# HGRN phase: reset mask of the gate scans, depth of the output-gate ring, and when the ScalarE loads the ln/exp table set

A Trainium2 kernel in Tile, reviewed for correctness before it was run.

## The reference

~~~python
import jax
import jax.numpy as jnp
from jax import lax
import numpy as np
D_MODEL = 1024
BATCH = 1
SEQ = 1024
DEPTH = 1
EPS = 1e-6
ATTN_GROUPS = ((128, 1), (512, 4), (2048, 16))
N_GROUPS = 3
HEADS_PER_GROUP = 8
HEAD_DIM = 64
ATTN_WIDTH = HEADS_PER_GROUP * HEAD_DIM
N_ATTN_HEADS = N_GROUPS * HEADS_PER_GROUP
ATTN_QKV_COLS = N_GROUPS * 3 * ATTN_WIDTH
NUM_BUCKETS = 32
REL_MAX_DISTANCE = 1024
NEG_INF = -1e30
HG_HEADS = 8
HG_DK = D_MODEL // HG_HEADS
HG_DV = D_MODEL // HG_HEADS
HG_WIDTH = HG_HEADS * HG_DV
HG_CHUNK = 32
SPLIT_SIZES = (ATTN_QKV_COLS, ATTN_WIDTH, HG_WIDTH, HG_WIDTH, HG_WIDTH, HG_WIDTH, HG_WIDTH, D_MODEL, D_MODEL)
IN_COLS = ATTN_QKV_COLS + ATTN_WIDTH + 5 * HG_WIDTH + 2 * D_MODEL
kernel_name = "hybrid_dilated_attn_hgrn2_block"
def rms_norm(t, w):
    t32 = t.astype(jnp.float32)
    return t32 * lax.rsqrt(jnp.mean(t32 * t32, axis=-1, keepdims=True) + EPS) * w.astype(jnp.float32)
def t5_bucket(rel):
    half = NUM_BUCKETS // 2
    max_exact = half // 2
    n = np.abs(rel)
    large = max_exact + (np.log(np.maximum(n, 1) / max_exact)
                         / np.log(REL_MAX_DISTANCE / max_exact) * (half - max_exact)).astype(np.int32)
    large = np.minimum(large, half - 1)
    return np.where(rel > 0, half, 0) + np.where(n < max_exact, n, large)
def dilated_window_attention(q, k, v, bias_table, window, dilation):
    B, S, H, Dh = q.shape
    side = (window // 2) // dilation
    blk = side
    L = S // dilation
    nb = -(-L // blk)
    Lp = nb * blk
    def to_blocks(t):
        t = t.reshape(B, L, dilation, H, Dh)
        t = jnp.pad(t, ((0, 0), (0, Lp - L), (0, 0), (0, 0), (0, 0)))
        return t.reshape(B, nb, blk, dilation, H, Dh)
    def with_halo(t):
        tp = jnp.pad(t, ((0, 0), (1, 1), (0, 0), (0, 0), (0, 0), (0, 0)))
        return jnp.concatenate([tp[:, :-2], tp[:, 1:-1], tp[:, 2:]], axis=2)
    def from_blocks(t):
        t = t.reshape((B, Lp) + t.shape[3:])[:, :L]
        return t.reshape((B, S) + t.shape[3:])
    qb = to_blocks(q) * (HEAD_DIM ** -0.5)
    kh = with_halo(to_blocks(k))
    vh = with_halo(to_blocks(v))
    i_idx = np.arange(blk)[:, None]
    j_idx = np.arange(3 * blk)[None, :]
    rel = j_idx - blk - i_idx
    bias = jnp.transpose(bias_table[t5_bucket(rel * dilation)], (2, 0, 1))
    t_key = np.arange(nb)[:, None, None] * blk - blk + j_idx[None]
    valid = (np.abs(rel)[None] <= side) & (t_key >= 0) & (t_key < L)
    s = jnp.einsum('bnqrhd,bnkrhd->bnrhqk', qb, kh) + bias
    s = jnp.where(valid[None, :, None, None], s, NEG_INF)
    m = jnp.max(s, axis=-1, keepdims=True)
    p = jnp.exp(s - m)
    den = jnp.transpose(jnp.sum(p, axis=-1), (0, 1, 4, 2, 3))
    o = jnp.einsum('bnrhqk,bnkrhd->bnqrhd', p, vh) / den[..., None]
    m = jnp.transpose(m[..., 0], (0, 1, 4, 2, 3))
    return from_blocks(o), from_blocks(m), from_blocks(den)
def gla_chunk_scan(q, k, v, log_f):
    B, T, H, DK = q.shape
    DV = v.shape[-1]
    N = T // HG_CHUNK
    def chunks(t):
        return t.reshape(B, N, HG_CHUNK, H, t.shape[-1]).transpose(1, 0, 3, 2, 4)
    qc, kc, vc, gc = chunks(q), chunks(k), chunks(v), chunks(log_f)
    b = jnp.cumsum(gc, axis=3)
    b_last = b[:, :, :, -1, :]
    q_t = qc * jnp.exp(b)
    k_t = kc * jnp.exp(-b)
    k_s = kc * jnp.exp(b_last[:, :, :, None, :] - b)
    lower = jnp.tril(jnp.ones((HG_CHUNK, HG_CHUNK), dtype=bool))
    a = jnp.where(lower, jnp.einsum('nbhik,nbhjk->nbhij', q_t, k_t), 0.0)
    o_intra = jnp.einsum('nbhij,nbhjv->nbhiv', a, vc)
    def step(state, xs):
        q_n, k_n, v_n, dec_n = xs
        o_n = jnp.einsum('bhik,bhkv->bhiv', q_n, state)
        state = dec_n[..., None] * state + jnp.einsum('bhik,bhiv->bhkv', k_n, v_n)
        return state, o_n
    s0 = jnp.zeros((B, H, DK, DV), jnp.float32)
    _, o_inter = lax.scan(step, s0, (q_t, k_s, vc, jnp.exp(b_last)))
    o = o_intra + o_inter
    return o.transpose(1, 0, 3, 2, 4).reshape(B, T, H, DV)
def hgrn2_scan(q, i, z_f, lb):
    f = lb + (1.0 - lb) * jax.nn.sigmoid(z_f)
    return gla_chunk_scan(q, 1.0 - f, i, jnp.log(f))
def setup_inputs(seed: int = 0) -> dict:
    key = jax.random.key(seed)
    ks = jax.random.split(key, 12)
    f32 = jnp.float32
    nrm = jax.random.normal
    return {
        "x": nrm(ks[0], (BATCH, SEQ, D_MODEL), f32),
        "norm_w": 1.0 + 0.02 * nrm(ks[1], (DEPTH, D_MODEL), f32),
        "w_in": nrm(ks[2], (DEPTH, D_MODEL, IN_COLS), f32) * D_MODEL ** -0.5,
        "q_norm_w": 1.0 + 0.02 * nrm(ks[3], (DEPTH, N_GROUPS, HEAD_DIM), f32),
        "k_norm_w": 1.0 + 0.02 * nrm(ks[4], (DEPTH, N_GROUPS, HEAD_DIM), f32),
        "rel_bias": 0.5 * nrm(ks[5], (NUM_BUCKETS, N_ATTN_HEADS), f32),
        "lb_fwd": 0.1 * nrm(ks[6], (DEPTH + 1, HG_HEADS * HG_DK), f32),
        "lb_bwd": 0.1 * nrm(ks[7], (DEPTH + 1, HG_HEADS * HG_DK), f32),
        "hg_norm_w": 1.0 + 0.02 * nrm(ks[8], (DEPTH, HG_DV), f32),
        "w_proj_a": nrm(ks[9], (DEPTH, ATTN_WIDTH, D_MODEL), f32) * ATTN_WIDTH ** -0.5,
        "w_proj_b": nrm(ks[10], (DEPTH, HG_WIDTH, D_MODEL), f32) * HG_WIDTH ** -0.5,
        "w_out": nrm(ks[11], (DEPTH, D_MODEL, D_MODEL), f32) * D_MODEL ** -0.5,
    }
def reference(x, norm_w, w_in, q_norm_w, k_norm_w, rel_bias, lb_fwd, lb_bwd, hg_norm_w,
              w_proj_a, w_proj_b, w_out):
    f32 = jnp.float32
    B, S, _ = x.shape
    split_points = np.cumsum(SPLIT_SIZES)[:-1].tolist()
    lb_f_all = jnp.cumsum(jax.nn.softmax(lb_fwd.astype(f32), axis=0), axis=0)
    lb_b_all = jnp.cumsum(jax.nn.softmax(lb_bwd.astype(f32), axis=0), axis=0)
    bias_tab = rel_bias.astype(f32)
    h_res = x.astype(f32)
    for layer in range(DEPTH):
        h = rms_norm(h_res, norm_w[layer])
        z = jnp.einsum('bsd,dc->bsc', h, w_in[layer].astype(f32))
        qkv_a, g_a, q_b, zf_fwd, zf_bwd, i_b, g_b, zgate_a, zgate_b = jnp.split(z, split_points, axis=-1)
        qkv_a = qkv_a.reshape(B, S, N_GROUPS, 3, HEADS_PER_GROUP, HEAD_DIM)
        outs, maxes, dens = [], [], []
        for g, (window, dilation) in enumerate(ATTN_GROUPS):
            q = rms_norm(qkv_a[:, :, g, 0], q_norm_w[layer, g])
            k = rms_norm(qkv_a[:, :, g, 1], k_norm_w[layer, g])
            v = qkv_a[:, :, g, 2]
            o_g, m_g, d_g = dilated_window_attention(
                q, k, v, bias_tab[:, g * HEADS_PER_GROUP:(g + 1) * HEADS_PER_GROUP], window, dilation)
            outs.append(o_g)
            maxes.append(m_g)
            dens.append(d_g)
        m_all = jnp.stack(maxes)
        wts = jnp.stack(dens) * jnp.exp(m_all - jnp.max(m_all, axis=0, keepdims=True))
        o_a = jnp.sum(wts[..., None] * jnp.stack(outs), axis=0) / jnp.sum(wts, axis=0)[..., None]
        y_a = jnp.einsum('bsc,cd->bsd', o_a.reshape(B, S, ATTN_WIDTH) * jax.nn.silu(g_a),
                         w_proj_a[layer].astype(f32))
        q_b = q_b.reshape(B, S, HG_HEADS, HG_DK)
        i_b = i_b.reshape(B, S, HG_HEADS, HG_DV)
        zf_fwd = zf_fwd.reshape(B, S, HG_HEADS, HG_DK)
        zf_bwd = zf_bwd.reshape(B, S, HG_HEADS, HG_DK)
        lb_f = lb_f_all[layer].reshape(HG_HEADS, HG_DK)
        lb_b = lb_b_all[layer].reshape(HG_HEADS, HG_DK)
        o_fwd = hgrn2_scan(q_b, i_b, zf_fwd, lb_f)
        o_bwd = jnp.flip(hgrn2_scan(jnp.flip(q_b, 1), jnp.flip(i_b, 1), jnp.flip(zf_bwd, 1), lb_b), 1)
        o_b = rms_norm(o_fwd + o_bwd, hg_norm_w[layer]) * jax.nn.silu(g_b.reshape(B, S, HG_HEADS, HG_DV))
        y_b = jnp.einsum('bsc,cd->bsd', o_b.reshape(B, S, HG_WIDTH), w_proj_b[layer].astype(f32))
        merged = jax.nn.sigmoid(zgate_a) * y_a + jax.nn.sigmoid(zgate_b) * y_b
        h_res = h_res + jnp.einsum('bsd,de->bse', merged, w_out[layer].astype(f32))
    return h_res.astype(x.dtype)
_drawn_inputs = setup_inputs
def setup_inputs(seed=0):
    import zlib
    import numpy as np
    out = dict(_drawn_inputs(seed))
    spreads = {}
    factors = {'norm_w': 3.82,
     'q_norm_w': 8.0,
     'k_norm_w': 8.0,
     'rel_bias': 3.989,
     'lb_fwd': 2.969,
     'lb_bwd': 2.939,
     'hg_norm_w': 8.0}
    for name, (base, spread) in spreads.items():
        noise = np.random.default_rng([zlib.crc32(name.encode()), seed]).standard_normal(out[name].shape)
        drawn = base * np.exp(spread * noise) if base else spread * noise
        out[name] = jnp.asarray(drawn.astype(out[name].dtype))
    for name, factor in factors.items():
        out[name] = (out[name] * factor).astype(out[name].dtype)
    return out
~~~

## The kernel before

This version passed the check below.

Parts that the change does not touch are left out, as marked.

~~~python
import heapq
from contextlib import ExitStack
import concourse.bass as bass
import concourse.tile as tile
from concourse import mybir
from concourse._compat import with_exitstack
F32 = mybir.dt.float32
F32R = mybir.dt.float32r
I32 = mybir.dt.int32
BF = mybir.dt.bfloat16
AF = mybir.ActivationFunctionType
OP = mybir.AluOpType
PSUM = bass.MemoryType.PSUM
SB = bass.MemoryType.SB
DRAM = bass.MemoryType.DRAM
S = 1024
D = 1024
EPS = 1e-6
NEG = -1e30
TABW = 384
WARM = 12
RING = 9
RAWS = 4
LEAD = 4
TAIL, LATE = 4, 4
EARLY = 8
QRAW, SPARE = 6, 7
LOWS = ("T2", "T4")
SQ, EA = 2, 6
VR, PT = 16, 7
# ... lines 31 to 47 left out
ALL = ((0, 128, 0, 1 << 30),)
# ... lines 49 to 86 left out
class Plan:
    HOP = 0.12
    def __init__(self, nc):
# ... lines 90 to 93 left out
        self.w, self.r = Book(), Book()
        self.table = "exp"
        self.wide = True
        self.pe = Engine(self, nc.tensor, "pe")
# ... lines 98 to 105 left out
    def note(self, key, op, args, kw):
        if op == "preload_act_table_set":
            self.t["act"] += 1.3
            self.table = "exp" if args[0].startswith("exp") else "ln"
            return
        aps = [x for x in (*args, *kw.values()) if isinstance(x, bass.AP)]
# ... lines 112 to 136 left out
        else:
# ... lines 138 to 149 left out
            elif key == "act":
                pace = 0.09 + n / 1200.0
                need = {AF.Sigmoid: ("sig",), AF.Ln: ("ln",), AF.Exp: ("exp", "ln")}.get(args[2])
                if need and self.table not in need:
                    self.table = need[0]
                    pace += 1.28
                if kw.get("accum_out") is not None:
# ... lines 157 to 182 left out
class Builder:
    AHEAD = 1.4
    BACK = 2.5
    SLACK = 0.6
# ... lines 187 to 441 left out
class Ring:
# ... lines 443 to 450 left out
    def get(self, dtype=None, name=None):
# ... lines 452 to 454 left out
        t = self.pool.tile(self.shape, dtype or self.dtype, tag=self.tag, name=f"{name or self.tag}_{k}", bufs=self.bufs)
# ... lines 456 to 470 left out
def rsqrt(b, pool, ss, n, scale, tag):
    v_ = b.p.dve
    v = pool.tile([128, n], F32, tag=tag + "v", name=b.name("rv"), bufs=2)
    i = pool.tile([128, n], I32, tag=tag + "i", name=b.name("ri"), bufs=2)
    r = pool.tile([128, n], F32, tag=tag + "r", name=b.name("rr"), bufs=3)
    t = pool.tile([128, n], F32, tag=tag + "t", name=b.name("rt"), bufs=2)
# ... lines 477 to 486 left out
def hybrid_block(ctx, tc, a, out):
    b = Builder(ctx, tc, a)
    a_, v_, g_, t_, s_ = b.p.act, b.p.dve, b.p.pool, b.p.pe, b.p.sp
    consts = ctx.enter_context(tc.tile_pool(name="consts", bufs=1))
    wpool = ctx.enter_context(tc.tile_pool(name="wts", bufs=1))
    stg = ctx.enter_context(tc.tile_pool(name="stg", bufs=3))
    tiny = ctx.enter_context(tc.tile_pool(name="tiny", bufs=2))
    dr = ctx.enter_context(tc.tile_pool(name="scratch", bufs=1, space=DRAM))
    tiny.tile([128, 72], F32, name="tinyPad", bufs=1)
    psx = [ctx.enter_context(ExitStack())]
    def psum(n):
        psx[0].close()
        for name, tag, k in (("gps", "g", n), ("bank", "b", 8 - n)):
            pool = psx[0].enter_context(tc.tile_pool(name=b.name(name), bufs=k, space=PSUM))
# ... lines 501 to 503 left out
    hpool = hctx.enter_context(tc.tile_pool(name="hT", bufs=1, side="right"))
# ... lines 505 to 525 left out
    for k in range(6):
        blocks += qk[2 * k:2 * k + 2] + sg[k:k + 1] + ([("gb", k)] if k < 4 else [])
    blocks += [("ga", 0), ("ga", 2)]
    def block_pages(kind, *at):
        if kind == "sg":
            return (*gate_pages(*at), *gate_pages(at[0], at[1] + 1))
        if kind == "ga":
            return tuple(some(72 + 2 * at[0], 4))
        if kind == "gb":
            return tuple(_dram(wi, (100 + 20 * at[0] + 4 * k) * 65536 + 256 + 128 * col, [[512, 128], [65536, 4], [1, 128]])
                         for col in range(2) for k in range(2))
# ... lines 537 to 554 left out
    nw = consts.tile([128, 8], F32, name="nw")
    hwc = consts.tile([128, 1], F32, name="hwc")
    ident = consts.tile([128, 128], F32, name="ident")
    consts.tile([128, 48], F32, name="pad")
    eps = consts.tile([128, 1], F32, name="eps")
    half_ones = consts.tile([128, 2], F32, name="half_ones")
# ... lines 561 to 564 left out
    a_.dma_start(nw, a["norm_w"])
    a_.preload_act_table_set("exp_and_others")
    a_.dma_start(ident, a["c_ident"])
    a_.dma_start(hwc, _dram(a["hg_norm_w"], 0, [[1, 128], [1, 1]]))
    a21 = ExitStack()
    a21pool = a21.enter_context(tc.tile_pool(name="h10", bufs=1))
    hq = [{}, {}]
    for t in range(2):
        for k in range(2):
            for e in range(2):
                pool = a21pool if (t, k) == (1, 0) else hpool
                hq[e][t, k] = pool.tile([128, 4, 512], F32R, name=f"h{'hl'[e]}{t}{k}")
# ... lines 577 to 579 left out
    mst = [tiny.tile([128, 2, 8, 8], F32, name=f"mst{g}", bufs=1) for g in range(3)]
    pctx = ExitStack()
    pre = pctx.enter_context(tc.tile_pool(name="pre", bufs=1))
    warm = pre.tile([128, 128], F32, name="warm")
    v_.memset(warm, 0.0)
    ones = pre.tile([128, 128], F32, name="ones")
    g_.memset(ones, 1.0)
    A0, A1 = 64, 576
    uhi = pre.tile([128, 8, 512], F32R, name="uhi")
    ulo = pre.tile([128, 8, 512], F32R, name="ulo")
# ... lines 590 to 592 left out
    def load_x(k, d):
        xs[k, d] = v_ring.get() if k else pre.tile([128, 512], F32, name=b.name("x"))
# ... lines 595 to 604 left out
    def square(k, d, x):
# ... lines 606 to 608 left out
        sq = pre.tile([128, 512], F32, tag="sq", name=b.name("sq"), bufs=SQ)
# ... lines 610 to 622 left out
    def spread(r):
        dg = pre.tile([128, 512], F32, tag="sq", name=b.name("dg"), bufs=SQ).rearrange("p (a t) -> p a t", a=4)
# ... lines 625 to 642 left out
    tabD = dr.tile([24, TABW], F32, name="tabD")
    skewD = dr.tile([24, 128 * TABW], F32, name="skewD")
    nqk = consts.tile([128, 6], F32, name="nqk")
    rb = pre.tile([33, 24], F32, name="rb")
    g_.memset(rb[32:33, :], NEG)
    oh = pre.tile([33, 3, TABW], F32, name="oh")
    def bias_rows():
# ... lines 650 to 653 left out
    def bias_tables(p):
        g_.tensor_scalar(nqk[:, 0:3], nqk[:, 0:3], -0.125 / 128.0, None, op0=OP.mult)
        g_.tensor_scalar(nqk[:, 3:6], nqk[:, 3:6], -1.0 / 128.0, None, op0=OP.mult)
        for g in range(3):
            t = stage.get()
# ... lines 659 to 668 left out
    oD = dr.tile([3, 4, 128, S], F32, name="oD")
    stD = dr.tile([3, 2, S, 8], F32, name="stD")
    alD = dr.tile([3, 2, 8, 8, 128], F32, name="alD")
    gaD = dr.tile([4, 2, 128, 512], F32, name="gaD")
    oaD = dr.tile([4, 2, 128, 512], F32, name="oaD")
    sgD = dr.tile([2, 8, 2, 128, 512], F32, name="sgD")
    obD = dr.tile([8, 2, 128, 512], F32, name="obD")
    ibD = dr.tile([2, 8, 128, 512], F32, name="ibD")
    qD = dr.tile([EARLY, 2, 128, 512], F32, name="qD")
    gbD = dr.tile([8, 2, 128, 512], F32, name="gbD")
    vD = dr.tile([3, S, 512], F32, name="vD")
    qkD = dr.tile([3, 2, 4, 128, S], F32, name="qkD")
    h10D = dr.tile([4, 128, 512], F32, name="h10D")
    wsD = dr.tile([2, 4, 4, 128, 512], F32, name="wsD")
# ... lines 683 to 693 left out
    def weight_sums():
        dst, src, add = sums_left.pop(0)
        if add:
            g_.dma_start(dst, src, accum_op=OP.add, max_dma_last_dim=2048)
        else:
            s_.dma_start(dst, src)
# ... lines 700 to 769 left out
    uv = [pre.tile([128, 512], F32, name=f"uv{j}") for j in range(4)]
# ... lines 771 to 782 left out
    def edge(d):
        x = xs[1, d][:, 384:512]
        g_.tensor_copy(uhi[:, d, 0:128], x)
        v_.tensor_tensor(ulo[:, d, 0:128], x, uhi[:, d, 0:128].bitcast(F32), op=OP.subtract)
    def pre_b(kk):
# ... lines 788 to 830 left out
    tpool = tctx.enter_context(tc.tile_pool(name="sumtmp", bufs=1))
    tmp = b.ring(tpool, "xs", 8, [128, 512])
    spool = sctx.enter_context(tc.tile_pool(name="sums", bufs=1, side="right"))
    blk["S"] = [[spool.tile([128, 4, 512], F32R, name=f"S{k}{'hl'[e]}") for e in range(2)] for k in range(4)]
# ... lines 835 to 861 left out
    def blocks_start():
# ... lines 863 to 866 left out
        blk["p"] = p = gctx.enter_context(tc.tile_pool(name="blocks", bufs=1))
        blk["raw"] = b.ring(p, "qraw", QRAW, [128, 512])
        blk["spare"] = b.ring(p, "spare", SPARE, [128, 512])
        blk["ones"] = p.tile([128, 128], F32R, name="headones")
        blk["lo"] = b.ring(p, "nlo", 2, [128, 512], F32R)
        blk["hi"] = b.ring(p, "nhi", 2, [128, 512], F32R)
        blk["y"] = b.ring(p, "ny", 4, [128, 512])
        a_.preload_act_table_set("natural_log_exp_and_others")
        v_.tensor_copy(blk["ones"].rearrange("p (j c) -> p j c", j=2),
                       half_ones[:, :, None].to_broadcast([128, 2, 64]))
# ... lines 877 to 920 left out
    def newton(g, hv, e, half, col, z, ps, y, y2):
# ... lines 922 to 925 left out
        R = (1, 4, 8)[g]
# ... lines 927 to 951 left out
    A = {op: [[hq[e][tk][:, c] for c in range(4)] for e in range(2)]
# ... lines 953 to 955 left out
    b.BACK = 1.2
    b.run_quads(A, [{"qk": put_qk, "sg": put_sg, "ga": put_ga, "gb": put_gb}[x[0]](*x[1:]) for x in blocks],
                [blk["spare"] if x[0] == "qk" else stage for x in blocks])
    b.BACK = 2.5
    pos += 7 * len(blocks)
    att = {}
    def attention_start(now=False):
# ... lines 963 to 967 left out
        p = hctx.enter_context(tc.tile_pool(name="h10b", bufs=1, side="right"))
        psum(2)
        b.eager, b.SLACK = True, 0.25
        ap = actx.enter_context(tc.tile_pool(name="attn", bufs=1))
# ... lines 972 to 975 left out
        for e in range(2):
            hq[e][1, 0] = p.tile([128, 4, 512], F32R, name=f"hb{'hl'[e]}")
# ... lines 978 to 1005 left out
    def load_v(g, hv, i):
# ... lines 1007 to 1013 left out
        else:
            R = (4, 8)[g - 1]
# ... lines 1016 to 1018 left out
    def load_bias(g, hv):
        W = 256 if g < 2 else 128
# ... lines 1021 to 1046 left out
    def scores(g, hv, i0):
# ... lines 1048 to 1053 left out
        if g == 1:
            for u in range(2):
                g_.memset(ss[u][:, :, 192 * (1 - u):192 * (1 - u) + 64], 0.0)
        neg = tiny.tile([128, 2, 4], F32, tag="neg", name=b.name("neg"), bufs=3)
        if g < 2:
# ... lines 1059 to 1165 left out
    def merge_maybe(now=False):
# ... lines 1167 to 1173 left out
        mer["p"] = mctx.enter_context(tc.tile_pool(name="merge", bufs=1))
        mer["sel"] = sel = mer["p"].tile([16, 4, 128], F32R, name="sel")
# ... lines 1176 to 1197 left out
    def alphas():
        M = mer["p"].tile([128, 8, 8], F32, name="mM")
        v_.tensor_tensor(M, nst[0][:, 0], nst[1][:, 0], op=OP.max)
        v_.tensor_tensor(M, M, nst[2][:, 0], op=OP.max)
        den = mer["p"].tile([128, 8, 8], F32, name="mden")
        tmp = mer["p"].tile([128, 8, 8], F32, name="mtmp")
        es = []
        for g in range(3):
            e = mer["p"].tile([128, 8, 8], F32, name=f"me{g}")
# ... lines 1207 to 1213 left out
        for g in range(3):
            v_.tensor_tensor(es[g], es[g], den, op=OP.mult)
            x = mer["p"].tile([128, 2, 8, 8], F32R, name=f"mx{g}")
# ... lines 1217 to 1220 left out
    def alphas_out(es):
# ... lines 1222 to 1224 left out
        at = mer["p"].tile([128, 3, 128], F32, name="alTs")
        a_.activation(at, p[:, 0:384].rearrange("p (g t) -> p g t", g=3), AF.Copy)
        s_.dma_start(alD.rearrange("g k t h q -> (k t h) g q"), at)
        ar = mer["p"].tile([16, 3, S], F32, name="alL")
# ... lines 1229 to 1233 left out
    def al_round(ar):
        ab = mer["p"].tile([16, 3, S], F32R, name="alB")
# ... lines 1236 to 1238 left out
    def merge_load(p, half):
        ld = {}
        def og_load(g):
# ... lines 1242 to 1244 left out
            else:
                R = 4 if g == 1 else 8
                U = S // R
# ... lines 1248 to 1269 left out
    def spread_al(p, half, ld):
# ... lines 1271 to 1278 left out
        v_.tensor_tensor(nat(ld[1], 2), nat(al[2], 2), per(ld[2], 2), op=OP.mult)
        g_.tensor_tensor(ld[0], ld[0], ld[1], op=OP.add)
        v_.tensor_tensor(acc, acc, ld[0], op=OP.add)
        v_.tensor_tensor(acc, acc, ld[3], op=OP.mult)
        store(oaD[p, half], acc)
        mer["out"] = mer.get("out", 0) + 1
        for g in range(3):
            mer["og"].done(ld[g])
        mer["gal"].done(ld[3])
    def merge_start():
        for g in (1, 2):
            nst[g] = mer["p"].tile([128, 2, 8, 8], F32, name=f"nst{g}")
        stats_out()
        b.task("act", [stD], stats_in, 3)
        b.task("dve", [], alphas, 3, lambda: "in" in nst and b.when_all([nst[1], nst[2]]))
        for k in range(8):
            merge_load(k // 2, k % 2)
    def evac_sg(w, j, half):
        def f(ps):
            t = stage.get()
            a_.activation(t, ps, AF.Copy)
            b.gps.done(ps)
            store(sgD[w, j, half], t)
        return f
    def evac_early(pr, i):
        def f(ps):
            t = stage.get()
            a_.activation(t, ps, AF.Copy)
            b.gps.done(ps)
            store(ibD[pr, i], t)
        return f
    def evac_qe(h, u):
        def f(ps):
            t = stage.get()
            a_.activation(t, ps, AF.Copy)
            b.gps.done(ps)
            store(qD[h, u], t)
        return f
    for pr in range(2):
        grs = [tok_group(pos, 128 * i, evac_early(pr, i), last=(i >= 6)) for i in range(8)]
        for k in range(7):
            if pr == 0 and k == 4:
                attention_start(True)
                b.until(lambda: att.get("h", 0) == 4)
            b.run_unit(grs[k:k + 1] if k < 6 else grs[6:])
            attention_start()
            merge_maybe()
        pos += 8
    for h in range(EARLY):
        for u in range(2):
            b.run_unit([T_group(pos, u, evac_qe(h, u), u == 1)])
            merge_maybe()
        pos += 2
    merge_maybe(True)
    for j in range(TAIL, LATE):
        for half in range(2):
            b.run_unit([T_group(pos, half, evac_sg(1, j, half), half == 1)])
        pos += 2
    b.until(lambda: mer.get("out", 0) == 8)
    b.drain()
    mctx.close()
    bctx = ExitStack()
    hp = bctx.enter_context(tc.tile_pool(name="hgrn", bufs=1))
    lbt = hp.tile([128, 2, 2, 8], F32, name="lbt")
    a_.dma_start(lbt, a["lb"])
    mx = hp.tile([128, 2, 8], F32, name="lbm")
    v_.tensor_tensor(mx, lbt[:, 0], lbt[:, 1], op=OP.max)
    for l in range(2):
        v_.tensor_tensor(lbt[:, l], lbt[:, l], mx, op=OP.subtract)
    v_.tensor_tensor(mx, lbt[:, 0], lbt[:, 1], op=OP.subtract)
    lb = hp.tile([128, 2, 8], F32, name="lbv")
    omlb = hp.tile([128, 2, 8], F32, name="omlb")
    lomlb = hp.tile([128, 2, 8], F32, name="lomlb")
    a_.activation(lb, mx, AF.Sigmoid)
    v_.tensor_scalar(omlb, lb, -1.0, 1.0, op0=OP.mult, op1=OP.add)
    v_.tensor_scalar(lomlb, omlb, 1e-37, None, op0=OP.max)
    a_.activation(lomlb, lomlb, AF.Ln)
    onw = hp.tile([128, 1], F32, name="onw")
    v_.tensor_scalar(onw, hwc, 1.0 / 256, None, op0=OP.mult)
    mX = hp.tile([128, 128], F32, name="mX")
    mY = hp.tile([128, 64], F32, name="mY")
    a_.dma_start(mX, a["c_mx"])
    a_.dma_start(mY, a["c_my"])
    BF = mybir.dt.bfloat16
    rst = [hp.tile([128, 512], BF, name=f"rst{d}") for d in range(2)]
    for d in range(2):
        g_.memset(rst[d], 1.0)
        e = 0 if d == 0 else 127
        g_.memset(rst[d].rearrange("p (c t) -> p c t", c=4)[:, :, e:e + 1], 0.0)
    YB = hp.tile([128, 4, 64], F32, name="YB")
    g_.memset(YB, 0.0)
    ig_ring = b.ring(hp, "ig", 8, [128, 256])
    gb_ring = b.ring(hp, "gb", 2, [128, 512])
    sk_ring = b.ring(hp, "sk", 7, [128, 512])
    qq_ring = b.ring(hp, "q", 2, [128, 512])
    qr_ring = b.ring(hp, "qr", 8, [128, 512])
    q2_ring = b.ring(hp, "q2", 6, [128, 4, 64])
    km_ring = b.ring(hp, "km", 4, [128, 512])
    kt_ring = b.ring(hp, "kT", 2, [128, 512])
    S_ring = b.ring(hp, "S", 4, [128, 512])
    xa_ring = b.ring(hp, "xa", 2, [128, 4, 128])
    on_ring = b.ring(hp, "on", 2, [128, 512])
    mm_ring = b.ring(hp, "mm", 4, [128, 3, 8])
    G_ring = b.ring(hp, "G", 4, [128, 8, 2])
    IG = {}
    GB, GI = {}, set()
    H = {}
    def load_ig(pr, i):
        t = ig_ring.get()
        s_.dma_start(t, ibD[pr // 2, i, :, 256 * (pr % 2):256 * (pr % 2) + 256])
        IG[pr, i] = t
    def load_q_early(h, u):
        t = qq_ring.get()
        s_.dma_start(t, qD[h, u])
        QQ[h, u] = t
    def load_gb(h, u):
        t = gb_ring.get()
        s_.dma_start(t, gbD[h, u])
        GB[h, u] = t
    SK, QQ = {}, {}
    def evac_f(h, d, u):
        def f(ps):
            t = sk_ring.get()
            a_.activation(t, ps, AF.Copy)
            b.gps.done(ps)
            SK[h, d, u] = t
            if d == 1 and u == 1:
                start_head(h)
        return f
    def evac_q(h, u):
        def f(ps):
            t = qq_ring.get()
            a_.activation(t, ps, AF.Copy)
            b.gps.done(ps)
            QQ[h, u] = t
        return f
    ORDER = ((0, 0), (0, 1), (1, 1), (1, 0))
    MID1, MID2, LAST = (31, 96), (95, 32), (127, 0)
    def c4(t):
        return t.rearrange("p (c t) -> p c t", c=4)
    def start_head(h):
        st = dict(used={}, mm=[None, None], G=[None, None], QR={}, Q2={}, KM={}, S={}, s=0, qm=0, km=0)
        H[h] = st
        for d in range(2):
            st["mm"][d] = mm_ring.get()
        b.task("act", [SK[h, d, u] for d, u in ORDER], lambda: logs(h), 4, lambda: qr_ring.soon(4))
    def gate(h, u):
        t = hp.tile([128, 512], F32, tag="Bc", name=b.name("gs"), bufs=2)
        a_.activation(t, GB[h, u], AF.Sigmoid)
        b.task("dve", [t], lambda: (v_.tensor_tensor(GB[h, u], GB[h, u], t, op=OP.mult), GI.add((h, u))), 3)
    def gates(h):
        for u in range(2):
            here = lambda u=u: (h, u) in GB and b.when_all([GB[h, u]])
            if here():
                gate(h, u)
            else:
                b.task("act", [], lambda u=u: gate(h, u), 4, here)
    def logs(h):
        for d, u in ORDER:
            a_.activation(SK[h, d, u], SK[h, d, u], AF.Sigmoid)
        if h:
            gates(h - 1)
        a_.preload_act_table_set("natural_log_exp_and_others")
        for d, u in ORDER:
            lf = qr_ring.get()
            a_.activation(lf, SK[h, d, u], AF.Ln, scale=omlb[:, d, h:h + 1], bias=lb[:, d, h:h + 1])
            b.task("dve", [lf], lambda d=d, u=u, lf=lf: sums(h, d, u, lf), 4, q2_ring.soon)
    def sums(h, d, u, lf):
        st = H[h]
        Bc = hp.tile([128, 512], F32, tag="Bc", name=b.name("Bc"), bufs=2)
        if d == 0:
            v_.tensor_tensor_scan(Bc, rst[0], lf, 0.0, op0=OP.mult, op1=OP.add)
        else:
            v_.tensor_tensor_scan(Bc[:, ::-1], rst[1][:, ::-1], lf[:, ::-1], 0.0, op0=OP.mult, op1=OP.add)
        B4 = c4(Bc)
        at = slice(4 * u, 4 * u + 4)
        g_.tensor_copy(st["mm"][d][:, 0:2, at].rearrange("p k c -> p c k"), B4[:, :, 31 + d:97:64])
        g_.tensor_copy(st["mm"][d][:, 2, at], B4[:, :, LAST[d]])
        sec = slice(64, 128) if d == 0 else slice(0, 64)
        D1 = lf
        v_.tensor_tensor(c4(D1), B4, B4[:, :, MID1[d]:MID1[d] + 1].to_broadcast([128, 4, 128]), op=OP.subtract)
        Q2 = q2_ring.get()
        v_.tensor_tensor(Q2, B4[:, :, sec], B4[:, :, MID2[d]:MID2[d] + 1].to_broadcast([128, 4, 64]),
                         op=OP.subtract)
        st["Q2"][d, u] = Q2
        b.task("act", [D1, Q2], lambda: exps_b(h, d, u, D1, Q2), 4, km_ring.soon)
    def exps_b(h, d, u, D1, Q2):
        st = H[h]
        fst, sec = (slice(0, 64), slice(64, 128)) if d == 0 else (slice(64, 128), slice(0, 64))
        KM = km_ring.get()
        a_.activation(c4(KM)[:, :, fst], c4(D1)[:, :, fst], AF.Exp, scale=-1.0, bias=lomlb[:, d, h:h + 1])
        a_.activation(c4(KM)[:, :, sec], Q2, AF.Exp, scale=-1.0, bias=lomlb[:, d, h:h + 1])
        QR = D1
        a_.activation(QR, D1, AF.Exp)
        a_.activation(Q2, Q2, AF.Exp)
        st["QR"][d, u], st["KM"][d, u] = QR, KM
        b.task("dve", [KM], lambda: k_mul(h, d, u), 3)
        b.task("dve", [], lambda: q_mul(h, d, u), 5, lambda: (h, u) in QQ and b.when_all([QQ[h, u], QR, Q2]))
        if h == 7 and len(st["QR"]) == 4:
            gates(h)
        if all((d, v) in st["QR"] for v in range(2)):
            b.task("dve", [st["mm"][d]], lambda: decay(h, d), 3, G_ring.soon)
    def decay(h, d):
        st = H[h]
        G = G_ring.get()
        mm = st["mm"][d]
        t = hp.tile([128, 8], F32, tag="Gt", name=b.name("Gt"), bufs=2)
        cur, nxt = (slice(0, 7), slice(1, 8)) if d == 0 else (slice(1, 8), slice(0, 7))
        v_.tensor_tensor(t[:, cur], mm[:, 2, cur], mm[:, d, nxt], op=OP.add)
        v_.tensor_tensor(G[:, cur, d], t[:, cur], mm[:, d, cur], op=OP.subtract)
        v_.tensor_tensor(G[:, cur, 1 - d], t[:, cur], mm[:, 1 - d, cur], op=OP.subtract)
        b.task("act", [G], lambda: decay_exp(h, d, G, cur), 3)
        mm_ring.done(mm)
    def decay_exp(h, d, G, cur):
        a_.activation(G[:, cur, :], G[:, cur, :], AF.Exp)
        H[h]["G"][d] = G
    def k_mul(h, d, u):
        st = H[h]
        KM = st["KM"][d, u]
        v_.scalar_tensor_tensor(KM, SK[h, d, u], -1.0, KM, op0=OP.add, op1=OP.mult)
        st["km"] += 1
        b.task("dve", [KM], lambda: k_state(h, d, u), 3,
               lambda: st["G"][d] is not None and (h // 2, 4 * u + 3) in IG and b.when_all([st["G"][d]]))
        xready(h)
    def xready(h):
        st = H[h]
        if st["qm"] == 4 and st["km"] == 4:
            for u in range(2):
                b.product(8, [t[d, u] for t in (st["QR"], st["Q2"], st["KM"]) for d in range(2)],
                          lambda u=u: cross(h, u), xa_ring.soon, merge=False, banks=2)
    def q_mul(h, d, u):
        st = H[h]
        sec = slice(64, 128) if d == 0 else slice(0, 64)
        q = QQ[h, u]
        v_.tensor_tensor(st["Q2"][d, u], st["Q2"][d, u], c4(q)[:, :, sec], op=OP.mult)
        v_.tensor_tensor(st["QR"][d, u], st["QR"][d, u], q, op=OP.mult)
        st["qm"] += 1
        if st["qm"] == 4:
            for v in range(2):
                qq_ring.done(QQ.pop((h, v)))
        xready(h)
    def chunks(d, u):
        c = [4 * u + k for k in range(4)]
        return [n for n in (c if d == 0 else c[::-1]) if n != (7 if d == 0 else 0)]
    def key_done(h, d, u):
        t = H[h]["used"]
        t[d, u] = t.get((d, u), 0) + 1
        if t[d, u] == 2:
            km_ring.done(H[h]["KM"][d, u])
    def k_state(h, d, u):
        st = H[h]
        cs = sorted(chunks(d, u))
        lo, hi_ = cs[0] - 4 * u, cs[-1] - 4 * u + 1
        G, KM = st["G"][d], st["KM"][d, u]
        ks = SK.pop((h, d, u))
        key_done(h, d, u)
        kv = lambda t: t.rearrange("p (c e t) -> p c e t", c=4, e=2)[:, lo:hi_]
        v_.tensor_tensor(kv(ks), kv(KM), G[:, cs[0]:cs[-1] + 1, :, None].to_broadcast([128, hi_ - lo, 2, 64]),
                                op=OP.mult)
        b.product(4, [ks], lambda: k_transpose(h, d, u, ks, cs),
                  lambda: kt_ring.soon() and (k_next[0] == 4 * h + ORDER.index((d, u))), merge=False)
    k_next = [0]
    def k_transpose(h, d, u, ks, cs):
        k_next[0] += 1
        ps = bank("kT")
        for n in cs:
            c = n - 4 * u
            t_.transpose(ps[:, 128 * c:128 * c + 128], ks[:, 128 * c:128 * c + 128], ident)
        sk_ring.done(ks)
        t = kt_ring.get()
        lo, hi_ = 128 * (cs[0] - 4 * u), 128 * (cs[-1] - 4 * u + 1)
        a_.activation(t[:, lo:hi_], ps[:, lo:hi_], AF.Copy)
        k = ORDER.index((d, u))
        b.product(5, [t, *(IG[h // 2, n] for n in cs)], lambda: states(h, d, u, t),
                  lambda: H[h]["s"] == k and (k % 2 == 1 or S_ring.soon(2)), merge=False)
    def states(h, d, u, kt):
        st = H[h]
        pr, sub = divmod(h, 2)
        cs = chunks(d, u)
        ps = bank("U")
        for n in cs:
            c = n - 4 * u
            t_.matmul(ps[:, 128 * c:128 * c + 128], kt[:, 128 * c:128 * c + 128],
                             IG[pr, n][:, 128 * sub:128 * sub + 128], start=True, stop=True)
        kt_ring.done(kt)
        st["s"] += 1
        G = st["G"][d]
        for n in cs:
            c = n - 4 * u
            m = n + 1 if d == 0 else n - 1
            if (d, m // 4) not in st["S"]:
                st["S"][d, m // 4] = S_ring.get()
            dst = c4(st["S"][d, m // 4])[:, m % 4, :]
            up = ps[:, 128 * c:128 * c + 128]
            if n == (0 if d == 0 else 7):
                v_.tensor_copy(dst, up)
            else:
                v_.scalar_tensor_tensor(dst, c4(st["S"][d, n // 4])[:, n % 4, :], G[:, n, d:d + 1], up,
                                               op0=OP.mult, op1=OP.add)
    def cross(h, u):
        st = H[h]
        X, Y = bank("X"), bank("Y")
        QR, Q2, KM = ([st[k][d, u] for d in range(2)] for k in ("QR", "Q2", "KM"))
        for c in range(4):
            f0 = 128 * c
            t_.matmul(X[0:64, f0:f0 + 128], KM[0][:, f0:f0 + 64], QR[0][:, f0:f0 + 128], start=True, stop=True)
            t_.matmul(X[64:128, f0:f0 + 128], KM[1][:, f0 + 64:f0 + 128], QR[1][:, f0:f0 + 128], start=True,
                             stop=True)
        for c in range(4):
            f0 = 128 * c
            t_.matmul(Y[0:64, 64 * c:64 * c + 64], KM[1][:, f0:f0 + 64], Q2[1][:, c, :], start=True, stop=True)
            t_.matmul(Y[64:128, 64 * c:64 * c + 64], KM[0][:, f0 + 64:f0 + 128], Q2[0][:, c, :], start=True,
                             stop=True)
        for d in range(2):
            q2_ring.done(Q2[d])
            key_done(h, d, u)
        xa = xa_ring.get()
        g_.memset(xa, 0.0)
        v_.copy_predicated(xa, mX.bitcast(I32)[:, None, :].to_broadcast([128, 4, 128]), c4(X))
        v_.copy_predicated(YB, mY.bitcast(I32)[:, None, :].to_broadcast([128, 4, 64]),
                                  Y[:, 0:256].rearrange("p (c t) -> p c t", c=4))
        for j in range(2):
            s = slice(64 * j, 64 * j + 64)
            v_.tensor_tensor(xa[s, :, s], xa[s, :, s], YB[s], op=OP.add)
        b.product(6, [xa], lambda: outputs(h, u, xa),
                  lambda: st["s"] == 4 and on_ring.soon() and all((h // 2, 4 * u + c) in IG for c in range(4))
                  and b.when_all(list(st["S"].values())), merge=False)
    def outputs(h, u, xa):
        st = H[h]
        pr, sub = divmod(h, 2)
        ps = bank("oB")
        for c in range(4):
            n = 4 * u + c
            f0 = 128 * c
            ops = [(xa[:, c, :], IG[pr, n][:, 128 * sub:128 * sub + 128])]
            if n > 0:
                ops.append((st["QR"][0, u][:, f0:f0 + 128], c4(st["S"][0, u])[:, c, :]))
            if n < 7:
                ops.append((st["QR"][1, u][:, f0:f0 + 128], c4(st["S"][1, u])[:, c, :]))
            for k, (l, r) in enumerate(ops):
                t_.matmul(ps[:, f0:f0 + 128], l, r, start=(k == 0), stop=(k == len(ops) - 1))
        b.bank.hold(ps)
        on = on_ring.get()
        a_.activation(on, ps, AF.Square)
        xa_ring.done(xa)
        st["o"] = st.get("o", 0) + 1
        for d in range(2):
            qr_ring.done(st["QR"][d, u])
        if st["o"] == 2:
            for t in st["S"].values():
                S_ring.done(t)
            for t in st["G"]:
                G_ring.done(t)
        if h % 2:
            for c in range(4):
                ig_ring.done(IG.pop((pr, 4 * u + c)))
        b.task("dve", [on], lambda: norm_out(h, u, ps, on), 2)
    def norm_out(h, u, ps, on):
        ss = tiny.tile([128, 4], F32, tag="ssb", name=b.name("ssb"), bufs=3)
        v_.tensor_reduce(ss, c4(on), axis=mybir.AxisListType.X, op=OP.add)
        b.task("act", [ss], lambda: norm_guess(h, u, ps, on, ss), 2)
    def norm_guess(h, u, ps, on, ss):
        y, y2 = (tiny.tile([128, 4], F32, tag=k, name=b.name(k), bufs=3) for k in ("oy", "oz"))
        a_.activation(y, ss, AF.Ln, scale=1.0 / 128, bias=eps)
        a_.activation(y, y, AF.Exp, scale=-0.5)
        a_.activation(y2, y, AF.Square)
        def newton():
            v_.scalar_tensor_tensor(y2, ss, 128 * EPS, y2, op0=OP.add, op1=OP.mult)
            v_.scalar_tensor_tensor(y, y2, -384.0, y, op0=OP.add, op1=OP.mult)
            b.task("act", [y], lambda: scale_out(h, u, ps, on, y), 2)
        b.task("dve", [y2], newton, 2)
    def scale_out(h, u, ps, on, r):
        for c in range(4):
            f0 = 128 * c
            a_.activation(on[:, f0:f0 + 128], ps[:, f0:f0 + 128], AF.Copy, scale=r[:, c:c + 1])
        b.bank.done(ps)
        b.product(7, [on], lambda: out_transpose(h, u, on),
                  lambda: stage.soon() and (h, u) in GI and b.when_all([GB[h, u]]), merge=False)
    def out_transpose(h, u, on):
        ps = bank("onT")
        for c in range(4):
            t_.transpose(ps[:, 128 * c:128 * c + 128], on[:, 128 * c:128 * c + 128], ident)
        on_ring.done(on)
        t = stage.get()
        v_.scalar_tensor_tensor(t, ps, onw, GB[h, u], op0=OP.mult, op1=OP.mult)
        gb_ring.done(GB.pop((h, u)))
        store(obD[h, u], t)
        H[h]["f"] = H[h].get("f", 0) + 1
    def load_pair(pr):
        for i in range(8):
            b.task("sp", [ibD], lambda i=i: load_ig(pr, i), 4, ig_ring.soon)
    b.low = "dma"
    for h in range(8):
        if h % 2 == 0:
            load_pair(h // 2)
        for u in range(2):
            if h < EARLY:
                b.task("sp", [qD], lambda h=h, u=u: load_q_early(h, u), 4, qq_ring.soon)
            b.task("sp", [gbD], lambda h=h, u=u: load_gb(h, u), 4, gb_ring.soon)
        for d in range(2):
            for u in range(2):
                b.run_unit([T_group(pos, u, evac_f(h, d, u), u == 1)])
            pos += 2
        if h >= EARLY:
            for u in range(2):
                b.run_unit([T_group(pos, u, evac_q(h, u), u == 1)])
            pos += 2
    OA, X = {}, {}
    ectx = {}
    def end_start():
        bctx.close()
        ectx["ep"] = ep = ctx.enter_context(tc.tile_pool(name="end", bufs=1))
        ectx["acc"] = b.ring(ep, "acc", 10, [128, 512])
        ectx["xh"] = b.ring(ep, "xh", 12, [128, 512], F32R)
        ectx["xl"] = b.ring(ep, "xl", 12, [128, 512], F32R)
        ectx["sg"] = b.ring(ep, "sg", 5, [128, 512])
        for k in range(8):
            b.task("sp", [oaD], lambda k=k: load_oa(k % 4, k // 4), 4, ectx["acc"].soon)
    def load_oa(j, half):
        t = ectx["acc"].get()
        s_.dma_start(t, oaD[j, half])
        b.task("act", [t], lambda: (OA.__setitem__((j, half), split_x(t)), ectx["acc"].done(t)), 4)
    def split_x(t):
        hi, lo = ectx["xh"].get(), ectx["xl"].get()
        a_.activation(hi, t, AF.Copy)
        v_.tensor_tensor(lo, t, hi.bitcast(F32), op=OP.subtract)
        return hi, lo
    def drop_x(pair):
        ectx["xh"].done(pair[0])
        ectx["xl"].done(pair[1])
    for j in range(LATE, 8):
        for half in range(2):
            b.run_unit([T_group(pos, half, evac_sg(1, j, half), half == 1)])
            if not ectx and all(st.get("f", 0) == 2 for st in H.values()):
                end_start()
        pos += 2
    b.drain()
    if not ectx:
        end_start()
        b.drain()
    hctx.close()
    assert pos == b.ops - 8, pos
    psum(4)
    ep, acc, sgr = ectx["ep"], ectx["acc"], ectx["sg"]
    ob = ctx.enter_context(tc.tile_pool(name="endo", bufs=1, side="right"))
    rawq = b.ring(ob, "eraw", 6, [128, 512])
    def load_ob(h, half):
        t = ob.tile([128, 512], F32, name=b.name("ob"))
        s_.dma_start(t, obD[h, half])
        X[half, h // 4, h % 4] = t
    SEVEN = ("11", "21", "T2", "T1", "T3", "22", "T4")
    LATER = ("11", "T2", "21", "T1", "T3", "22", "T4")
    def near(tiles):
        return b.when_all(tiles) and all(b.p.free(t) <= b.p.t["pe"] + b.AHEAD for t in tiles)
    def more(dst, src):
        g_.dma_start(dst, src, accum_op=OP.add)
    def in_order(work, order):
        at = [0]
# ... lines 1737 to 1869 left out
    MA, M = {}, {}
    sgs, open_ = {}, set()
    def evac_ya(j, half):
        def f(ps):
            t = ob.tile([128, 512], F32, name=b.name("ma"))
# ... lines 1875 to 1880 left out
    AT = (("21", 0, 0), ("T3", 1, 1), ("22", 0, 1), ("T4", 1, 0))
# ... lines 1882 to 1961 left out
_OUT = (1, 1024, 1024)
# ... lines 1963 to 2031 left out
def _build(arrays):
    import concourse.bacc as _bacc
    nc = _bacc.Bacc("TRN2", target_bir_lowering=False, num_devices=1)
    args = {n: nc.dram_tensor(f"in_{n}_dram", v.shape, mybir.dt.from_np(v.dtype), kind="ExternalInput").ap()
            for n, v in arrays.items()}
    out = nc.dram_tensor("out_0_dram", (S, D), F32, kind="ExternalOutput").ap()
# ... lines 2038 to 2047 left out
~~~

## The change

The change aims to cut ScalarE table switches in the HGRN part. A helper, `ln_exp`, loads the set that holds both ln and exp whenever the planner's `table` says another set is active, so an Exp that follows a late Sigmoid no longer pulls in an exp-only set that the next Ln must replace. A third `gb` slot lets the output-gate tiles arrive earlier, so their sigmoids join those of the next head. One reset mask now serves both scan directions, which gives back part of the space.

~~~diff
--- before.py
+++ after.py
@@ -1359,17 +1359,15 @@
     mY = hp.tile([128, 64], F32, name="mY")
     a_.dma_start(mX, a["c_mx"])
     a_.dma_start(mY, a["c_my"])
     BF = mybir.dt.bfloat16
-    rst = [hp.tile([128, 512], BF, name=f"rst{d}") for d in range(2)]
-    for d in range(2):
-        g_.memset(rst[d], 1.0)
-        e = 0 if d == 0 else 127
-        g_.memset(rst[d].rearrange("p (c t) -> p c t", c=4)[:, :, e:e + 1], 0.0)
+    rst = hp.tile([128, 512], BF, name="rst")
+    g_.memset(rst, 1.0)
+    g_.memset(rst.rearrange("p (c t) -> p c t", c=4)[:, :, 0:1], 0.0)
     YB = hp.tile([128, 4, 64], F32, name="YB")
     g_.memset(YB, 0.0)
     ig_ring = b.ring(hp, "ig", 8, [128, 256])
-    gb_ring = b.ring(hp, "gb", 2, [128, 512])
+    gb_ring = b.ring(hp, "gb", 3, [128, 512])
     sk_ring = b.ring(hp, "sk", 7, [128, 512])
     qq_ring = b.ring(hp, "q", 2, [128, 512])
     qr_ring = b.ring(hp, "qr", 8, [128, 512])
     q2_ring = b.ring(hp, "q2", 6, [128, 4, 64])
@@ -1437,20 +1435,20 @@
         for d, u in ORDER:
             a_.activation(SK[h, d, u], SK[h, d, u], AF.Sigmoid)
         if h:
             gates(h - 1)
-        a_.preload_act_table_set("natural_log_exp_and_others")
+        ln_exp()
         for d, u in ORDER:
             lf = qr_ring.get()
             a_.activation(lf, SK[h, d, u], AF.Ln, scale=omlb[:, d, h:h + 1], bias=lb[:, d, h:h + 1])
             b.task("dve", [lf], lambda d=d, u=u, lf=lf: sums(h, d, u, lf), 4, q2_ring.soon)
     def sums(h, d, u, lf):
         st = H[h]
         Bc = hp.tile([128, 512], F32, tag="Bc", name=b.name("Bc"), bufs=2)
         if d == 0:
-            v_.tensor_tensor_scan(Bc, rst[0], lf, 0.0, op0=OP.mult, op1=OP.add)
+            v_.tensor_tensor_scan(Bc, rst, lf, 0.0, op0=OP.mult, op1=OP.add)
         else:
-            v_.tensor_tensor_scan(Bc[:, ::-1], rst[1][:, ::-1], lf[:, ::-1], 0.0, op0=OP.mult, op1=OP.add)
+            v_.tensor_tensor_scan(Bc[:, ::-1], rst, lf[:, ::-1], 0.0, op0=OP.mult, op1=OP.add)
         B4 = c4(Bc)
         at = slice(4 * u, 4 * u + 4)
         g_.tensor_copy(st["mm"][d][:, 0:2, at].rearrange("p k c -> p c k"), B4[:, :, 31 + d:97:64])
         g_.tensor_copy(st["mm"][d][:, 2, at], B4[:, :, LAST[d]])
@@ -1461,9 +1459,13 @@
         v_.tensor_tensor(Q2, B4[:, :, sec], B4[:, :, MID2[d]:MID2[d] + 1].to_broadcast([128, 4, 64]),
                          op=OP.subtract)
         st["Q2"][d, u] = Q2
         b.task("act", [D1, Q2], lambda: exps_b(h, d, u, D1, Q2), 4, km_ring.soon)
+    def ln_exp():
+        if b.p.table != "ln":
+            a_.preload_act_table_set("natural_log_exp_and_others")
     def exps_b(h, d, u, D1, Q2):
+        ln_exp()
         st = H[h]
         fst, sec = (slice(0, 64), slice(64, 128)) if d == 0 else (slice(64, 128), slice(0, 64))
         KM = km_ring.get()
         a_.activation(c4(KM)[:, :, fst], c4(D1)[:, :, fst], AF.Exp, scale=-1.0, bias=lomlb[:, d, h:h + 1])
@@ -1489,8 +1491,9 @@
         v_.tensor_tensor(G[:, cur, 1 - d], t[:, cur], mm[:, 1 - d, cur], op=OP.subtract)
         b.task("act", [G], lambda: decay_exp(h, d, G, cur), 3)
         mm_ring.done(mm)
     def decay_exp(h, d, G, cur):
+        ln_exp()
         a_.activation(G[:, cur, :], G[:, cur, :], AF.Exp)
         H[h]["G"][d] = G
     def k_mul(h, d, u):
         st = H[h]
@@ -1638,8 +1641,9 @@
         v_.tensor_reduce(ss, c4(on), axis=mybir.AxisListType.X, op=OP.add)
         b.task("act", [ss], lambda: norm_guess(h, u, ps, on, ss), 2)
     def norm_guess(h, u, ps, on, ss):
         y, y2 = (tiny.tile([128, 4], F32, tag=k, name=b.name(k), bufs=3) for k in ("oy", "oz"))
+        ln_exp()
         a_.activation(y, ss, AF.Ln, scale=1.0 / 128, bias=eps)
         a_.activation(y, y, AF.Exp, scale=-0.5)
         a_.activation(y2, y, AF.Square)
         def newton():
~~~

## The check

The check is the build for the chip, then a run in the instruction-level simulator with its race detector on. The run must end, and the outputs must be finite and agree with the reference within bounds. The ways it can end:

A. it passes
B. a data race: two accesses to the same memory (SBUF, PSUM or DRAM) that nothing orders, a PSUM bank conflict among them
C. a semaphore race: a wait that different increments can meet, or an increment or clear that is not ordered with a wait and can change what the wait sees
D. deadlock or hang: instructions wait on each other for ever, whether the build finds the cycle, the simulator stops, or the run times out
E. NaN or inf turns up in an output or on the way
F. wrong values: finite, but they differ from the reference by more than the check allows
G. a read of memory that was never written or still holds another tile's data, or an access out of bounds
H. the build refuses the kernel: no space, an operand or instruction that the hardware rules do not allow, or a check of the builder such as low-precision accumulation
I. the chip stops the program with an error

## The review, before the run

**Reset mask.** The old backward mask had zeros at 127, 255, 383 and 511 and was read as `rst[1][:, ::-1]`. Position i of the reversed view is element 511-i, so the scan met its zeros at steps 0, 128, 256 and 384. The new `rst` has zeros at 0, 128, 256 and 384 and is read forwards, while `Bc[:, ::-1]` and `lf[:, ::-1]` stay reversed. The multiplier is the same at every step. All 512 elements are written by `g_.memset(rst, 1.0)` before the zeros are laid over them, and afterwards the tile is only read. Shape and dtype are unchanged.

**Table set.** `ln_exp` consults `b.p.table`, which `note` sets to "ln" for the preload and to "sig" at a Sigmoid.
- In `logs`, four Sigmoids always come just before the call, so the preload is never skipped there.
- In `exps_b`, `decay_exp` and `norm_guess`, the call replaces the load that would otherwise come from the first Exp or Ln.
- After the initial `lomlb` Ln the planner says "ln", although the set really loaded may lack exp. The first `logs` then runs Sigmoids and preloads before any HGRN Exp.
- If the planner and the real engine state disagreed, the cost would be time. The Trainium skill's "ScalarE: Activation LUTs" says a compiler pass normally puts a load before each activation that needs one. The old code already relied on that for Exps after a deferred gate.

`ln_exp` is defined below `logs` in the text. Both are closures, and the first call comes from `run_unit` after every definition, so the name is bound.

**gb ring, 2 to 3.** `load_gb` fills a slot from `gbD`. `gate` and its DVE multiply update it in place, `out_transpose` reads it, and only then does `gb_ring.done(GB.pop((h, u)))` free it. Reuse is therefore ordered after the last reader. Loads are queued in (h, u) order under one condition, `gb_ring.soon`. With three slots, (h,0), (h,1) and (h+1,0) can be resident. Nothing waits for the third slot to stay empty, so the extra slot adds no wait cycle. `gbD` is written in the earlier block phase and named in the task's dependencies.

**Shared `Bc` tag.** `gate` takes its temporary from tag "Bc" with `bufs=2`, as does `sums`. Two gate temporaries plus a scan issued before the gate multiplies would make the scan wait on later DVE code. This hazard was already there.
- Inside `logs` the gates that are not deferred precede the Ln instructions, and their multiplies have priority 3 against 4 for `sums`, so this head's scans come after them.
- Scans of the previous head should already be issued. `logs` needs `qr_ring.soon(4)`, meaning the head two back has passed `outputs`. Its `cross` has then returned the Q2 slots those scans needed.

The shifted timing leaves a small deadlock chance.

**Space.** One mask removed saves 512 × 2 = 1024 bytes per partition, and one gb slot adds 512 × 4 = 2048, for a net +1 KiB. The visible `hgrn` tiles come to about 89 KiB before the change. The resident `h` tiles take 8 × 8 KiB = 64 KiB. Against the roughly 208 KiB usable by the skill's "SBUF — State Buffer" page, about 55 KiB remains for weights, stage, constants and tiny. Those sizes are partly hidden, so the fit cannot be proved. Merging the masks suggests the room was counted. This is the place that deserves the least trust.

**Unchanged.** PSUM banks, matmul start and stop flags, `has_written` behaviour, the km, q2, S and ig rings, and the DRAM traffic patterns are the same. Numerics are the same apart from which loaded set supplies Exp or Ln. The end-phase pools open after `bctx.close()`, so the extra 1 KiB does not reach them.

Chances: A 0.82, B 0.01, C 0.01, D 0.04, E 0.01, F 0.02, G 0.01, H 0.07, I 0.01.

Forecast: A

## The result

The version passed the check. It also gave the right result on a Trainium2 chip.

## Which parts matter

Each of these was run through the same check:

- the change without its part at lines 1371 to 1371 (from `gb_ring = b.ring(hp, "gb", 2, [128, 512])`) of the kernel before: passed the check
- the change without its part at lines 1441 to 1441 (from `a_.preload_act_table_set("natural_log_exp_and_others")`) of the kernel before: passed the check

## Why

**The mask.** The old backward scan read `rst[1][:, ::-1]`, whose zeros lay at elements 127, 255, 383 and 511. Step i of that view reads element 511 - i, so the zeros arrived at steps 384, 256, 128 and 0. The new `rst` has its zeros at 0, 128, 256 and 384 and is read forwards, so they arrive at the same steps. The data and output keep their reversal in `v_.tensor_tensor_scan(Bc[:, ::-1], rst, lf[:, ::-1], 0.0, op0=OP.mult, op1=OP.add)`, so the backward scan computes what it did before.

The slip lies close by. Had `[:, ::-1]` stayed on the shared mask, the zeros would have come at steps 127, 255, 383 and 511. Each chunk's running sum would have been dropped at its last step and carried into the next chunk at its first. The values would be wrong (not run).

**The table helper.** `ln_exp` trusts `b.p.table`, which `note` updates as the kernel issues ScalarE instructions. In `logs`, four Sigmoids on `SK` come directly before the call, with the optional `gates(h - 1)` between. The planner therefore holds "sig", and the condition is always true there.

That agrees with the run that kept the old unconditional preload, which also passed. By the printed code both forms issue the same preload at that point.

In `exps_b`, `decay_exp` and `norm_guess` the call comes before the first Exp or Ln, and no Sigmoid stands between the call and the last Exp or Ln of that function. In `exps_b` for head 7, `gates(h)` runs after all four Exps. A later `decay_exp` or `norm_guess` call that finds "sig" then loads the shared set.

If the planner's record were wrong, the Trainium skill's "ScalarE: Activation LUTs" says a back-end pass puts a load before every activation that needs one. The expected cost is then time rather than wrong numbers.

**The gate ring.** Each `GB` tile is filled by `s_.dma_start(t, gbD[h, u])`. It is sigmoided into a temporary and multiplied in place, and it is last read by `v_.scalar_tensor_tensor(t, ps, onw, GB[h, u], op0=OP.mult, op1=OP.mult)`. The next line, `gb_ring.done(GB.pop((h, u)))`, gives the slot back.

The product that runs `out_transpose` requires `(h, u) in GI`, so the multiply is issued first. Loads are gated by `gb_ring.soon`, and a third slot lets one run earlier. The run with the ring left at two slots passed too, so the check does not depend on the third slot. Popping the entry before that last read would have made the lookup of `GB[h, u]` fail while the kernel was being built (not run).

**Space.** One mask fewer frees 1 KiB per partition and one gate slot more takes 2 KiB, so the pool grows by 1 KiB. The passing build shows that it fits.

**What stays open.** No run isolates the shared mask or the three new calls outside `logs`; they are covered by the pass of the whole version and by the two partial runs, which keep them. No timing is shown, so whether table switches were saved is unknown. The room left in SBUF is not shown either.

## On a chip

A simulator pass alone need not show that the right table set is active on the chip: the Trainium skill's "ScalarE: Activation LUTs" says a function missing from the active set does not fault and yields smooth wrong values. Here the version also gave the right result on a Trainium2 chip, which closes that for the inputs used. How much time the change saves on a chip is shown nowhere.

## The review in hindsight

The forecast was right. The deciding step was working out the mask positions: "element 511-i, so the scan met its zeros at steps 0, 128, 256 and 384". That was the place where the change touched the arithmetic most directly.

The statement that in `logs` "the preload is never skipped there" was also sound, and the run with the unconditional preload agrees with it. Tracing the gate tile through `out_transpose` to `gb_ring.done(GB.pop((h, u)))` closed the reuse question, and the passes with two and with three slots agree.

One step was stated more firmly than the printed code allows. The review read `qr_ring.soon(4)` as "meaning the head two back has passed `outputs`". The body of `soon` is not printed, and the name may only promise that slots will be free shortly. That step served the `Bc` worry, which the change did not create, so the forecast rested little on it.

The space estimate was rightly marked as unproved. The net growth of 1 KiB was correct, and the build settled the fit.

## What to carry to other kernels

When two masks are merged into one for a forward and a reversed scan, write down the step at which each zero meets the data, before and after. The mask must be reversed only if its zeros are stored in memory order rather than scan order. When a table load becomes conditional on a tracked state, check at each call what the last activation was, that the tracked name stands for the set really loaded, and that no function of another set comes between the load and its use. When a ring gets deeper, find the last reader, confirm that the release follows it, and add up the bytes.
